# A change to a kernel

A Trainium2 kernel in Tile. Each change is traced through the code before it is run; then its result is given, and at the end why.

## The inputs

From the reference program:

~~~python
D_MODEL = 1024
BATCH = 1
SEQ = 1024
DEPTH = 2
N_MIXERS = 2
N_A_LAYERS = (DEPTH + N_MIXERS - 1) // N_MIXERS
N_B_LAYERS = DEPTH // N_MIXERS
SSM_EXPAND = 2
D_INNER = SSM_EXPAND * D_MODEL
HEAD_DIM = 64
N_HEADS = D_INNER // HEAD_DIM
N_GROUPS = 4
HEADS_PER_GROUP = N_HEADS // N_GROUPS
D_STATE = 128
SSM_CONV = 4
CONV_DIM = D_INNER + 2 * N_GROUPS * D_STATE
D_IN_PROJ = 2 * D_INNER + 2 * N_GROUPS * D_STATE + N_HEADS
CHUNK = 128
DT_MIN = 0.001
DT_MAX = 0.1
CONV_KERNEL = 31
D_FF = -(-8 * D_MODEL // (3 * 256)) * 256
EPS = 1e-5
kernel_name = "hybrid_ssd_conformer_trunk"
_drawn_inputs = setup_inputs
def setup_inputs(seed: int = 0) -> dict:
    key = jax.random.key(seed)
    ks = iter(jax.random.split(key, 40))
    def nrm(shape, scale):
        return jax.random.normal(next(ks), shape, jnp.float32) * scale
    na, nb = N_A_LAYERS, N_B_LAYERS
    x = nrm((BATCH, SEQ, D_MODEL), 1.0)
    u = jax.random.uniform(next(ks), (na, N_HEADS), jnp.float32)
    dt0 = jnp.exp(u * (math.log(DT_MAX) - math.log(DT_MIN)) + math.log(DT_MIN))
    dt0 = jnp.maximum(dt0, 1e-4)
    ssm_dt_bias = dt0 + jnp.log(-jnp.expm1(-dt0))
    ssm_a_log = jnp.log(jax.random.uniform(next(ks), (na, N_HEADS), jnp.float32, 1.0, 16.0))
    return {
        "x": x,
        "ssm_norm": 1.0 + nrm((na, D_MODEL), 0.05),
        "ssm_w_in": nrm((na, D_MODEL, D_IN_PROJ), D_MODEL ** -0.5),
        "ssm_conv_w": nrm((na, SSM_CONV, CONV_DIM), SSM_CONV ** -0.5),
        "ssm_conv_b": nrm((na, CONV_DIM), 0.02),
        "ssm_dt_bias": ssm_dt_bias,
        "ssm_a_log": ssm_a_log,
        "ssm_d": 1.0 + nrm((na, N_HEADS), 0.1),
        "ssm_gate_norm": 1.0 + nrm((na, D_INNER), 0.05),
        "ssm_w_out": nrm((na, D_INNER, D_MODEL), D_INNER ** -0.5),
        "cv_norm": 1.0 + nrm((nb, D_MODEL), 0.05),
        "cv_w_pw1": nrm((nb, D_MODEL, 2 * D_MODEL), D_MODEL ** -0.5),
        "cv_b_pw1": nrm((nb, 2 * D_MODEL), 0.02),
        "cv_dw_w": nrm((nb, CONV_KERNEL, D_MODEL), CONV_KERNEL ** -0.5),
        "cv_dw_b": nrm((nb, D_MODEL), 0.02),
        "cv_ln_g": 1.0 + nrm((nb, D_MODEL), 0.05),
        "cv_ln_b": nrm((nb, D_MODEL), 0.02),
        "cv_w_pw2": nrm((nb, D_MODEL, D_MODEL), D_MODEL ** -0.5),
        "cv_b_pw2": nrm((nb, D_MODEL), 0.02),
        "ffn_norm": 1.0 + nrm((DEPTH, D_MODEL), 0.05),
        "ffn_w_gate": nrm((DEPTH, D_MODEL, D_FF), D_MODEL ** -0.5),
        "ffn_w_up": nrm((DEPTH, D_MODEL, D_FF), D_MODEL ** -0.5),
        "ffn_w_down": nrm((DEPTH, D_FF, D_MODEL), D_FF ** -0.5),
        "final_norm": 1.0 + nrm((D_MODEL,), 0.05),
    }
def setup_inputs(seed=0):
    import zlib
    import numpy as np
    out = dict(_drawn_inputs(seed))
    spreads = {}
    factors = {'cv_norm': 2.73, 'cv_b_pw1': 6.642, 'cv_dw_b': 11.923, 'cv_ln_b': 7.398, 'cv_b_pw2': 4.492}
    for name, (base, spread) in spreads.items():
        noise = np.random.default_rng([zlib.crc32(name.encode()), seed]).standard_normal(out[name].shape)
        drawn = base * np.exp(spread * noise) if base else spread * noise
        out[name] = __import__('jax').numpy.asarray(drawn.astype(out[name].dtype))
    for name, factor in factors.items():
        out[name] = (out[name] * factor).astype(out[name].dtype)
    return out
~~~

## The kernel

This version passes the check below. Parts that the changes do not touch are left out, as marked.

~~~python
from collections import deque
from contextlib import ExitStack
import concourse.bass as bass
import concourse.tile as tile
from concourse import mybir
from concourse.masks import make_identity
F32 = mybir.dt.float32
F32R = mybir.dt.float32r
AF = mybir.ActivationFunctionType
ALU = mybir.AluOpType
AX = mybir.AxisListType
PSUM = bass.MemoryType.PSUM
P = 128
L = 1024
D = 1024
T = 512
KD = D // P
NG = 4
NZ = T // P
DFF = 2816
NF = DFF // P
# ... lines 22 to 39 left out
HT = T // 2
MM = 0.2315
MH = 0.119
class Slots:
    def __init__(self, pool, prefix, n, shape):
        self.pool, self.prefix, self.shape = pool, prefix, shape
        self.free = deque(range(n))
        self.own = {}
        self.cnt = 0
    def new(self, name, dt=F32):
        assert self.free, [x[2] for x in self.own.values()]
        i = self.free.popleft()
        self.cnt += 1
        t = self.pool.tile(self.shape, dt, tag=f"{self.prefix}{i}", name=f"{name}_{self.prefix}{self.cnt}")
        self.own[id(t)] = (i, t, name)
        return t
    def drop(self, *ts):
        for t in ts:
            i = self.own.pop(id(t))[0]
            self.free.append(i)
class Unit:
    def __init__(self, run, load=None, t=0.0, pre=()):
        self.run, self.load, self.t, self.pre, self.then = run, load, t, pre, None
def weave(main, fill):
    out, n, m, j = [], len(main), len(fill), 0
    for i, f in enumerate(main):
        out.append(f)
        want = (i + 1) * m // n
        out += fill[j:want]
        j = want
    return out
def put(q, *at):
    out = []
    for i in range(len(q) + 1):
        for k, units in at:
            if (k if k >= 0 else len(q) + k) == i:
                out += units
        out += q[i:i + 1]
    return out
def at(units, places):
    return [(p, units[i:i + 1] if i < len(places) - 1 else units[i:]) for i, p in enumerate(places)]
class Trunk:
    def __init__(self, ctx, tc, io):
        self.tc, self.nc, self.io = tc, tc.nc, io
        self.cp = ctx.enter_context(tc.tile_pool(name="cp", bufs=1))
        self.wp = ctx.enter_context(tc.tile_pool(name="wp", bufs=1))
        self.ps = ctx.enter_context(tc.tile_pool(name="ps", bufs=1, space=PSUM))
        self.banks(mm=(0, 1, 2, 3), ss=(4, 5, 6, 7))
        self.big = Slots(self.cp, "b", NBIG, [P, 4, T])
        self.half = Slots(self.cp, "x", NHALF, [P, 4, HT])
        self.small = Slots(self.cp, "s", NSMALL, [P, T])
        self.n = 0
        self.weng = None
# ... lines 93 to 95 left out
    def banks(self, **use):
        self.use, self.turn = use, dict.fromkeys(use, 0)
    def bank(self, tag):
        if tag not in self.use:
            tag = "all" if "all" in self.use else "mm"
        i = self.use[tag][self.turn[tag] % len(self.use[tag])]
        self.turn[tag] += 1
        return self.ps.tile([P, T], F32, tag=f"p{i}", name=self.nm(f"p{i}"))
    def bank2(self):
        return self.bank("all")
    def consts(self):
        nc, cp = self.nc, self.cp
# ... lines 108 to 144 left out
    def halves(self):
        nc, cp = self.nc, self.cp
# ... lines 147 to 152 left out
    def warm(self, n):
        acc = self.bank("mm")
        for _ in range(n):
# ... lines 156 to 159 left out
    def split(self, hi, lo, src, eng=None):
        self.nc.scalar.activation(hi, src, AF.Copy)
        (eng or self.nc.vector).tensor_tensor(lo, src, hi.bitcast(F32), ALU.subtract)
    def weight(self, src, kk, cols=P, into=None):
        nc = self.nc
        st = self.wp.tile([P, 8, P], F32, tag="wst", bufs=2, name=self.nm("wst"))
        stv = st.rearrange("p k c -> p (k c)")[:, :kk * cols].rearrange("p (k c) -> p k c", c=cols)
        nc.sync.dma_start(stv, src)
        out = []
        for k0 in range(0, kk, 4):
            n = min(4, kk - k0)
            if into is None:
                hi = self.wp.tile([P, 4, P], F32R, tag="whi", bufs=4, name=self.nm("whi"))
                lo = self.wp.tile([P, 4, P], F32R, tag="wlo", bufs=4, name=self.nm("wlo"))
            else:
                hi, lo = (into[:, i + k0 // 4].rearrange("p (k c) -> p k c", c=P) for i in (0, 2))
            self.split(hi[:, :n, :cols], lo[:, :n, :cols], stv[:, k0:k0 + n], self.weng)
            out += [(hi[:, k, :cols], lo[:, k, :cols]) for k in range(n)]
# ... lines 178 to 184 left out
    def sq_add(self, key, x, pool=False, add=None):
# ... lines 186 to 192 left out
        if key not in self.sums:
            self.sums[key] = self.small.new("ssum")
            square(self.sums[key][:, :w])
            return
        s = self.sums[key][:, :w]
        q = self.small.new("sq")
        square(q[:, :w])
        (add or nc.vector).tensor_tensor(s, s, q[:, :w], ALU.add)
        self.small.drop(q)
    def sqrt_table(self, s):
        self.nc.scalar.activation(self.spare, s[:, :1], AF.Sqrt)
    def rstd_a(self, key, n, tag="ss", nz=NZ):
        nc = self.nc
        s = self.sums.pop(key)
        st = self.bank(tag)
        for z in range(nz):
            nc.tensor.matmul(st[:, z:z + 1], s[:, z * P:(z + 1) * P], self.ones[:, :1], start=True, stop=True)
        self.small.drop(s)
        w = self.cp.tile([P, 16], F32, tag="stat", bufs=3, name=self.nm("stat"))
        v, r, t = w[:, 0:nz], w[:, 4:4 + nz], w[:, 8:8 + nz]
        nc.vector.tensor_scalar(v, st[:, :nz], 1.0 / n, EPS, op0=ALU.mult, op1=ALU.add)
# ... lines 214 to 217 left out
        nc.vector.scalar_tensor_tensor(r, t, 1.5, r, op0=ALU.add, op1=ALU.mult)
        rh = self.cp.tile([P, NZ], F32R, tag="rh", bufs=3, name=self.nm("rh"))[:, :nz]
        nc.vector.tensor_copy(rh, r)
        nc.vector.tensor_tensor(t, r, rh.bitcast(F32), ALU.subtract)
        dg = self.small.new("dgh", F32R), self.small.new("dgl", F32R)
        id4 = self.ident.unsqueeze(1).to_broadcast([P, nz, P])
        for d, x in zip(dg, (rh.bitcast(F32), t)):
            nc.vector.tensor_tensor(d[:, :nz * P].rearrange("p (z l) -> p z l", l=P), id4,
                                    x.unsqueeze(2).to_broadcast([P, nz, P]), ALU.mult)
        return dg
    def rstd_b(self, dg, tag="ss", nz=NZ):
        bc = self.bank(tag)[:, :nz * P]
        for k, d in enumerate(dg):
            self.nc.tensor.matmul(bc, self.onesr, d[:, :nz * P], start=k == 0, stop=k == 1)
        self.small.drop(*dg)
# ... lines 233 to 239 stand in the diff
            st["dg"] = self.rstd_a(("h", b), D)
        def second(d0):
            if d0 == 0:
                st["bc"] = self.rstd_b(st["dg"])
                if keep is not None:
                    nc.scalar.activation(keep, st["bc"], AF.Copy)
# ... lines 246 to 261 stand in the diff
        nc = self.nc
        bigs, u = [], []
        for d in range(KD):
            if d % 4 == 0:
                bigs += [self.big.new("rhi", F32R), self.big.new("rlo", F32R)]
            hi, lo = bigs[-2][:, d % 4], bigs[-1][:, d % 4]
            x, g = self.hv(b)[d], self.pcol(gname, d)
            nc.scalar.activation(hi, x, AF.Copy, scale=g)
            nc.vector.scalar_tensor_tensor(lo, x, g, hi.bitcast(F32), op0=ALU.mult, op1=ALU.subtract)
            self.sq_add(("h", b), x, add=nc.gpsimd if d in (2, 4, 6) else None)
            u.append((hi, lo))
        return u, bigs
    def drop_u(self, b):
        return Unit(lambda: self.big.drop(*self.UB.pop(b)))
    def load_x(self, b):
        for q in range(2):
            t = self.cp.tile([P, 4, T], F32, name=f"h{b}{q}")
            self.h[b].append(t)
            for j in range(4):
                self.nc.sync.dma_start(t[:, j], self.io["xT"][4 * q + j, :, b * T:(b + 1) * T])
# ... lines 282 to 284 left out
    def mixer_setup(self):
        nc = self.nc
        b = self.big
# ... lines 288 to 298 left out
        self.CBM, self.BTOK, self.HT = (self.c_ms[:, i] for i in range(3))
# ... lines 300 to 302 left out
    def dt_path(self, b, u=None, fac=None):
        st = {}
        def load():
            st["w"] = self.weight(self.io["w_dt"], 8, 32)
        def gemm():
            st["acc"] = self.bank("mm")
            self.gemm(st["acc"][:32], st["w"], self.U[b] if u is None else u)
        return [Unit(gemm, load), Unit(lambda: self.dt_pre(b, st["acc"], fac)), Unit(lambda: self.dt_post(b))]
    def dt_pre(self, b, acc, fac):
        nc = self.nc
        raw = self.small.new("dtraw")
        o = PAR_OFF["dt_bias"]
        if fac is not None:
            nc.vector.tensor_tensor(raw[:32], acc[:32], fac[:32], ALU.mult)
            acc = raw
        nc.vector.tensor_scalar(raw[:32], acc[:32], self.par[:32, o:o + 1], None, op0=ALU.add)
        tp = self.bank("ss")
        for z in range(NZ):
            nc.tensor.transpose(tp[:, z * 32:(z + 1) * 32], raw[:32, z * P:(z + 1) * P], self.ident[:32, :32])
        self.small.drop(raw)
        dt = self.dtn = self.dtns[self.ndt % 2]
        self.ndt += 1
        sa, sb = self.small.new("dta"), self.small.new("dtb")
        v, m, e, t = (sa[:, 128 * i:128 * i + 128] for i in range(4))
        t2, p = (sb[:, 128 * i:128 * i + 128] for i in range(2))
        ts, tt, stt = nc.vector.tensor_scalar, nc.vector.tensor_tensor, nc.vector.scalar_tensor_tensor
        nc.vector.tensor_copy(v, tp[:, :128])
        ts(m, v, 0.0, None, op0=ALU.max)
        stt(e, m, -2.0, v, op0=ALU.mult, op1=ALU.add)
        nc.scalar.activation(e, e, AF.Exp)
        ts(t, e, 2.0, None, op0=ALU.add)
        nc.vector.reciprocal(t, t)
        tt(t, t, e, ALU.mult)
        tt(t2, t, t, ALU.mult)
        ts(p, t2, 1.0 / 15, None, op0=ALU.mult)
        for c in (13, 11, 9, 7, 5, 3):
            stt(p, p, 1.0 / c, t2, op0=ALU.add, op1=ALU.mult)
        stt(p, p, 1.0, t, op0=ALU.add, op1=ALU.mult)
        stt(dt, p, 2.0, m, op0=ALU.mult, op1=ALU.add)
        self.small.drop(sa, sb)
    def dt_post(self, b):
        nc, dt = self.nc, self.dtn
        tt, stt = nc.vector.tensor_tensor, nc.vector.scalar_tensor_tensor
# ... lines 346 to 398 left out
        W = {}
# ... lines 400 to 425 left out
    def ssd(self, i):
# ... lines 427 to 433 left out
        st = {}
        tt = nc.vector.tensor_tensor
# ... lines 436 to 438 left out
        first = lambda z: b == 0 and z == 0
        last = lambda z: b == 1 and z == NZ - 1
# ... lines 441 to 449 left out
        def A(z):
# ... lines 451 to 477 left out
        def decay(z):
            w = slice(z * P, (z + 2) * P)
            for a in range(2):
                eb = self.bank("ss")
                for j in range(2):
                    gp = slice(32 * g, 32 * g + 8)
# ... lines 484 to 487 left out
                nc.scalar.activation(self.c_em[:, 2 + a], eb, AF.Copy)
        def C(z):
            XS, SZ = self.XS[i], self.SZ[i]
            EB = self.EB[:, :, z % 2]
            if not first(z):
                O = self.bank("ss")
                for j in range(4):
                    nc.tensor.matmul(O[:, zs(j)], H[:, zs(j)], CT[:, zs(z)], start=True, stop=True)
                tt(EB, EB, r4(O), ALU.mult)
            Y = self.bank("ss")
            for q in range(2):
                E = st.pop(("m", z, q))
# ... lines 500 to 504 left out
            if not last(z):
                S = self.bank("ss")
                nc.tensor.matmul(S, self.BTOK[:, zs(z)], self.XDD[z % 2], start=True, stop=True)
                if first(z):
                    nc.scalar.activation(H, S, AF.Copy)
                else:
                    nc.gpsimd.tensor_tensor(r8(self.HT), r8(H), head(self.et, z), ALU.mult)
                    tt(H, self.HT, S, ALU.add)
            if not first(z):
                tt(EB, EB, r4(Y), ALU.add)
            for j in range(4):
                src = Y[:, zs(j)] if first(z) else EB[:, j]
                nc.vector.scalar_tensor_tensor(EB[:, j], XS[:, j, zs(z)], self.pcol("dskip", 4 * g + j), src,
                                               op0=ALU.mult, op1=ALU.add)
            tt(SZ[:, :, zs(z)], SZ[:, :, zs(z)], EB, ALU.mult)
            if z == 0:
                self.sums["g", i] = self.small.new("gsum")
            sq = self.small.new("gsq")
            nc.scalar.activation(r4(sq), SZ[:, :, zs(z)], AF.Square, scale=0.5)
            nc.vector.tensor_reduce(self.sums["g", i][:, zs(z)], sq.rearrange("p (j l) -> p l j", l=P),
                                    axis=AX.X, op=ALU.add)
            self.small.drop(sq)
        def t1():
            self.big.drop(self.XS.pop(i))
            st["dg"] = self.rstd_a(("g", i), 512)
        def t2():
            SZ = self.SZ.pop(i)
            bc = self.rstd_b(st["dg"])
            yh, yl = self.big.new("yh", F32R), self.big.new("yl", F32R)
            for j in range(4):
                nc.vector.scalar_tensor_tensor(SZ[:, j], SZ[:, j], self.gh[:, 4 * g + j:4 * g + j + 1], bc,
                                               op0=ALU.mult, op1=ALU.mult)
                self.split(yh[:, j], yl[:, j], SZ[:, j])
            self.big.drop(SZ)
            self.YN[i] = (yh, yl)
        steps = [prep, lambda: A(0), lambda: (B(0), decay(0)), lambda: A(1)]
        for z in range(NZ):
            steps.append(lambda z=z: (C(z), decay(2)) if z == 1 else C(z))
            if z + 1 < NZ:
                steps.append(lambda z=z: B(z + 1))
            if z + 2 < NZ:
                steps.append(lambda z=z: A(z + 2))
        return [Unit(f) for f in steps + [t1, t2]]
    def w_out(self, i):
        b, g = divmod(i, NG)
        W = {}
        def load(d):
            W[d] = self.weight(self.io["w_out"][8 * g + d], 4)
        def run(d):
            yh, yl = self.YN[i]
            acc = self.bank("mm")
            self.gemm(acc, W.pop(d), [(yh[:, j], yl[:, j]) for j in range(4)])
            h = self.hv(b)[d]
            self.nc.vector.tensor_tensor(h, h, acc, ALU.add)
            if g == NG - 1:
                self.sq_add(("h", b), h)
            if d == KD - 1:
                self.big.drop(yh, yl)
# ... lines 563 to 577 stand in the diff
            self.split(v[:, :4], v[:, 4:], x)
# ... lines 579 to 632 stand in the diff
            for (wh, wl), (xh, xl) in zip(W.pop(wn), self.TU[b][un]):
                for x, y in ((wl, xh), (wh, xl), (wh, xh)):
                    nc.tensor.matmul(to, x, y, start=n == 0 and not more, stop=n == 11, skip_group_check=True)
                    n += 1
# ... lines 637 to 672 stand in the diff
        def hl(b, f):
            t = hid[b][f // 2]
            return t[:, f % 2], t[:, 2 + f % 2]
        def load_gu(f, s):
            p, m = divmod(f0 + f, 2)
            W[f, s] = self.weight(self.io["w_gu"][l, p, s, :, 2 * m:2 * m + 2].rearrange("p a k c -> p (a k) c"), 8)
        def gu(f, s):
            w = W.pop((f, s))
            for b in blocks:
                W["acc", b, s] = self.bank2()
                self.gemm(W["acc", b, s], w, self.U[b])
            if s == 0:
                return
            for b in blocks:
                if f % 2 == 0:
                    hid[b].append(self.big.new("hid", F32R))
                t = self.small.new("sg")
                nc.scalar.activation(t, W.pop(("acc", b, 0)), AF.Silu)
# ... lines 691 to 710 stand in the diff
        def dn(d, c, part):
            w = W["d", d]
            if d == 1 and done:
                self.sqrt_table(self.sums[("h", done[0]) + part])
            for b in blocks:
                acc = self.bank2()[:, c]
                self.gemm(acc, w, [tuple(x[:, c] for x in hl(b, f)) for f in range(nf)])
                h = self.hv(b)[d][:, c]
                nc.vector.tensor_tensor(h, h, acc, ALU.add)
                if b in done:
                    self.sq_add(("h", b) + part, h)
# ... lines 722 to 751 stand in the diff
        nc = self.nc
        W = {}
        def load(j, s):
            W[j, s] = self.weight(self.io["w_pw1"][j, :, s], 8)
        def run(j, s):
            W["acc", s] = self.bank2()
            self.gemm(W["acc", s], W.pop((j, s)), self.U[b])
            if s == 0:
                return
            if j % 3 == 0:
                self.ci.append(self.big.new("ci"))
            x = self.cin(j)
            dst = x[:, HALO:]
            if b == 1:
                nc.gpsimd.tensor_copy(x[:, :HALO], self.halo[:, j])
            t = self.small.new("sig")
            nc.scalar.activation(t, W.pop(("acc", 1)), AF.Sigmoid, bias=self.pcol("b_pw1", 8 + j))
            nc.vector.scalar_tensor_tensor(dst, W.pop(("acc", 0)), self.pcol("b_pw1", j), t, op0=ALU.add, op1=ALU.mult)
            self.small.drop(t)
            if b == 0:
                nc.gpsimd.tensor_copy(self.halo[:, j], x[:, T:])
            if j == 7:
                self.big.drop(*self.UB.pop(b))
        return [Unit(lambda j=j, s=s: run(j, s), lambda j=j, s=s: load(j, s), 24 * MM)
                for j in range(8) for s in range(2)]
    def conv31(self, b, delay):
        nc, tc = self.nc, self.tc
        def tile_(j):
            keep = tc.cur_priority
            tc.cur_priority = keep + delay
            if j % 4 == 0:
                self.co[b].append(self.big.new("co"))
# ... lines 784 to 786 left out
            acc = self.bank("cv")
            nc.vector.tensor_scalar(acc, x[:, HALO:], w(0), self.pcol("dw_b", j), op0=ALU.mult, op1=ALU.add)
            for s in range(1, 31):
                if b == 0:
                    nc.vector.scalar_tensor_tensor(acc[:, s:], x[:, HALO:TW - s], w(s), acc[:, s:], op0=ALU.mult, op1=ALU.add)
                else:
                    nc.vector.scalar_tensor_tensor(acc if s < 30 else c, x[:, HALO - s:TW - s], w(s), acc,
                                                   op0=ALU.mult, op1=ALU.add)
            if b == 0:
                nc.scalar.activation(c, acc, AF.Copy)
            if j == 7:
                self.big.drop(*self.ci)
                self.ci = []
            tc.cur_priority = keep
        return [Unit(lambda j=j: tile_(j)) for j in range(8)]
    def cnorm(self, b):
        nc = self.nc
        st = {}
        cs = lambda: [self.co[b][j // 4][:, j % 4] for j in range(8)]
        def total():
            s = st["s"] = self.small.new("msum")
            c = cs()
            nc.vector.tensor_tensor(s, c[0], c[1], ALU.add)
            for x in c[2:]:
                nc.vector.tensor_tensor(s, s, x, ALU.add)
        def center(j0):
            if j0 == 0:
                st["mu"] = self.bank2()
                nc.tensor.matmul(st["mu"], self.ones, st["s"], start=True, stop=True)
                self.small.drop(st["s"])
            for c in cs()[j0:j0 + 4]:
                nc.vector.scalar_tensor_tensor(c, st["mu"], -1.0 / D, c, op0=ALU.mult, op1=ALU.add)
                self.sq_add(("c", b), c)
        def first():
            st["dg"] = self.rstd_a(("c", b), D)
        def second(j0):
            if j0 == 0:
                st["bc"] = self.rstd_b(st["dg"])
                self.LU[b], self.LB[b], st["c"] = [], [], cs()
            bigs = self.LB[b]
            for j in range(j0, j0 + 2):
                c = st["c"][j]
                if j % 4 == 0:
                    bigs += [self.big.new("lh", F32R), self.big.new("ll", F32R)]
                nc.vector.tensor_tensor(c, c, st["bc"], ALU.mult)
                nc.scalar.activation(c, c, AF.Silu, scale=self.pcol("ln_g", j), bias=self.pcol("ln_b", j))
                hi, lo = bigs[-2][:, j % 4], bigs[-1][:, j % 4]
                self.split(hi, lo, c)
                self.LU[b].append((hi, lo))
                if j % 4 == 3:
                    self.big.drop(self.co[b][j // 4])
        return ([Unit(total)] + [Unit(lambda j=j: center(j)) for j in (0, 4)] + [Unit(first)]
                + [Unit(lambda j=j: second(j)) for j in range(0, 8, 2)])
    def pw2(self, b):
        nc = self.nc
        W = {}
        def load(d):
            W[d] = self.weight(self.io["w_pw2"][d], 8)
        def run(d):
            acc = self.bank2()
            self.gemm(acc, W.pop(d), self.LU[b])
            h = self.hv(b)[d]
            nc.vector.scalar_tensor_tensor(h, acc, self.pcol("b_pw2", d), h, op0=ALU.add, op1=ALU.add)
            self.sq_add(("h", b), h)
            if d == KD - 1:
                self.big.drop(*self.LB[b])
        return [Unit(lambda d=d: run(d), lambda d=d: load(d), 24 * MM) for d in range(KD)]
    def final(self, b, part=()):
        nc = self.nc
        st = {}
        n = T // 2 if part else T
        t0 = part[0] if part else 0
        def first():
            st["dg"] = self.rstd_a(("h", b) + part, D, nz=n // P)
        def second():
            bc = self.rstd_b(st["dg"], nz=n // P)
            for d in range(KD):
                h = self.hv(b)[d][:, t0:t0 + n]
                nc.vector.scalar_tensor_tensor(h, h, self.pcol("final", d), bc, op0=ALU.mult, op1=ALU.mult)
                nc.sync.dma_start(self.io["yT"][d, :, b * T + t0:b * T + t0 + n], h)
        return [Unit(first), Unit(second)]
# ... lines 868 to 874 stand in the diff
        self.mixer_setup()
        fac = self.small.new("fac")
        raw = []
        dt = self.dt_path(0, raw, fac)
        early, ip = self.in_proj(0, raw, fac)
        dt[0].load()
        self.load_x(0)
        self.warm(10)
        early[0].load()
        u, rb = self.raw_u(0, "ssm_norm")
        self.halves()
        raw += u
        nu = self.norm_u(0, "ssm_norm", 0, fac, (0, 1, 3, 5, 7))
        dt[0].load = early[0].load = None
        q = dt[:1] + nu + early + [call(lambda: self.big.drop(*rb))] + dt[1:] + [call(self.selects)] + ip[:NR]
        q += [call(lambda: self.small.drop(fac))] + ip[NR:]
        q += [call(self.load_x, 1)]
        for i in range(8):
            wo = self.w_out(i - 1) if i else []
            post = []
            if i == 3:
                dtp = self.dt_path(1)
                ip = self.in_proj(4)
                n1 = self.norm_u(1, "ssm_norm")
                fill = [self.drop_u(0)] + put(wo, *at(n1, (0, 2, 3, 4, 6))) + dtp[:1] + ip[:1] + dtp[1:2] + ip[1:]
                post = dtp[2:]
            elif i < 7:
                ip = self.in_proj(i + 1)
                fill = ([call(self.x_sums, 1)] if i == 2 else []) + ip[:3] + wo + ip[3:]
            else:
                ag, ad = self.ffn(0, 18, 4, [0])
# ... lines 906 to 917 stand in the diff
        q += put(c[:2], *at(n0, (0, 1))) + [call(self.phase, 6, nc.gpsimd)]
        for j in range(8):
            q += p1[2 * j:2 * j + 2] + (cv[j:j + 1] if j < 4 else [])
# ... lines 921 to 930 stand in the diff
        q += put(c[:2], *at(n1, (0, 1))) + [call(self.phase, 6, nc.gpsimd)]
        for j in range(8):
            q += p1[2 * j:2 * j + 2] + (cv[j:j + 1] if j < 4 else [])
# ... lines 934 to 949 stand in the diff
    def emit(self, q):
        loads = [k for k, u in enumerate(q) if u.load]
        done = 0
        begin, early = 0.0, []
        for k, u in enumerate(q):
            early += [(begin - lead, fn) for lead, fn in u.pre]
            u.begin = begin
            begin += u.t
        early.sort(key=lambda x: x[0])
        def ahead(fn):
            keep = self.tc.cur_priority
            self.tc.cur_priority = keep - BOOST
            fn()
            self.tc.cur_priority = keep + (self.tc.cur_priority - keep + BOOST)
        for k, u in enumerate(q):
            while early and early[0][0] <= u.begin + 1e-6:
                ahead(early.pop(0)[1])
            while done < len(loads) and (loads[done] <= k or (sum(1 for x in loads[:done] if x >= k) < 1 + AHEAD
                                                              and q[loads[done]].begin < u.begin + 14)):
                ahead(q[loads[done]].load)
                done += 1
            u.run()
            if u.then:
                u.then()
def build(nc, tc, io):
    with ExitStack() as ctx:
        Trunk(ctx, tc, io).run()
def layout(inputs):
    import numpy as np
    f = {k: np.asarray(v) for k, v in inputs.items()}
    cols = lambda v: v.reshape(-1, P).T
    def tiles(w, k):
        return w.reshape(k, P, -1, P).transpose(2, 1, 0, 3)
    pieces = {
# ... lines 984 to 986 left out
        "gate": cols(f["ssm_gate_norm"][0]),
# ... lines 988 to 995 left out
        "ffn_norm": f["ffn_norm"].reshape(16, P).T,
# ... lines 997 to 1000 left out
    a = {"par": np.concatenate([pieces[n] for n, _ in _PAR], axis=1)}
    a["xT"] = f["x"][0].T.reshape(KD, P, L)
# ... lines 1003 to 1010 left out
    a["w_out"] = wo.reshape(32, P, 4, P)
    gu = np.stack([f["ffn_w_gate"].reshape(2, 8, P, NF, P), f["ffn_w_up"].reshape(2, 8, P, NF, P)], axis=0)
    gu = gu.reshape(2, 2, 2, 4, P, NF // 2, 2, P)
    a["w_gu"] = gu.transpose(1, 5, 0, 4, 6, 2, 3, 7).reshape(2, NF // 2, 2, P, 4, 4, P)
# ... lines 1015 to 1018 left out
def kernel(**inputs):
# ... lines 1020 to 1023 left out
    io = {}
    for name, a in arrays.items():
        io[name] = nc.dram_tensor(name, a.shape, mybir.dt.from_np(a.dtype), kind="ExternalInput").ap()
    io["yT"] = nc.dram_tensor("yT", (KD, P, L), F32, kind="ExternalOutput").ap()
    with tile.TileContext(nc) as tc:
        build(nc, tc, io)
    r = _run(nc, [arrays], core_ids=[0])
    return r.results[0]["yT"].reshape(D, L).T.reshape(1, L, D)
~~~

## The check

Each version is built for the chip and then run in the instruction-level simulator with its race detector on. The run must end, and the outputs must be finite and agree with the reference within bounds. A version can fail by a data race, a semaphore race, a deadlock, NaN or inf, wrong values, a read of memory that it has not written, or a refusal by the build. The simulator fills memory that was never written with NaN and refuses most reads of bytes that still belong to an earlier tile. Tile gives a tile its slot at its first write; tiles of one tag take their slots in the order in which the code first writes them, while other ready work may be reordered; a deadlock over slots is found when the kernel is built.

## Change 1, to the kernel above

~~~diff
--- before.py
+++ after.py
@@ -233,7 +233,7 @@
         return bc
     def hv(self, b):
         return [self.h[b][d // 4][:, d % 4] for d in range(KD)]
-    def norm_u(self, b, gname, g0=0, keep=None, pool=()):
+    def norm_u(self, b, gname, g0=0, keep=None, pool=(), whole=False):
         nc = self.nc
         st = {}
         def first():
@@ -246,16 +246,19 @@
                 if b in self.UB:
                     self.big.drop(*self.UB.pop(b))
                 self.U[b], self.UB[b] = [], []
+                if whole:
+                    self.RU[b] = [self.big.new("ru"), self.big.new("ru")]
             bigs = self.UB[b]
             for d in range(d0, d0 + 2):
                 if d % 4 == 0:
                     bigs += [self.big.new("uhi", F32R), self.big.new("ulo", F32R)]
                 hi, lo = bigs[-2][:, d % 4], bigs[-1][:, d % 4]
-                t = self.small.new("un")
+                t = self.RU[b][d // 4][:, d % 4] if whole else self.small.new("un")
                 nc.vector.scalar_tensor_tensor(t, self.hv(b)[d], self.pcol(gname, g0 + d), st["bc"],
                                                op0=ALU.mult, op1=ALU.mult)
                 self.split(hi, lo, t, nc.gpsimd if d in pool else None)
-                self.small.drop(t)
+                if not whole:
+                    self.small.drop(t)
                 self.U[b].append((hi, lo))
         return [Unit(first)] + [Unit(lambda d=d: second(d)) for d in range(0, KD, 2)]
     def raw_u(self, b, gname):
@@ -563,15 +566,15 @@
         return [Unit(lambda d=d: run(d), lambda d=d: load(d)) for d in range(KD)]
     def sums_u(self, b):
         nc = self.nc
-        st = {}
         tt, stt = nc.vector.tensor_tensor, nc.vector.scalar_tensor_tensor
-        lo, hi = slice(0, HT), slice(HT, T)
-        def join():
-            st["R"] = [self.big.new("rs"), self.big.new("rs")]
-            for q, r in enumerate(st["R"]):
-                h, l = self.UB[b][2 * q:2 * q + 2]
-                nc.gpsimd.tensor_tensor(r, h.bitcast(F32), l.bitcast(F32), ALU.add)
-            self.TU[b], self.TB[b] = {}, []
+        lo, hi = slice(HT, T), slice(0, HT)
+        f32 = lambda x: x.bitcast(F32)
+        def join(q):
+            if q == 0:
+                self.RU[b] = [self.big.new("ru"), self.big.new("ru")]
+            h, l = self.UB[b][2 * q:2 * q + 2]
+            for j in (slice(0, 2), slice(2, 4)):
+                tt(self.RU[b][q][:, j], f32(h[:, j]), f32(l[:, j]), ALU.add)
         def keep(name, x):
             t = self.big.new("tu", F32R)
             v = t.rearrange("p a (x y) -> p (a x) y", y=HT)
@@ -579,54 +582,57 @@
             self.TU[b][name] = [(v[:, k], v[:, 4 + k]) for k in range(4)]
             self.TB[b].append(t)
         def first():
-            r0, r1 = st["R"]
+            r0, r1 = self.RU[b]
+            self.TU[b], self.TB[b] = {}, []
             tt(r0[:, :, lo], r0[:, :, lo], r0[:, :, hi], ALU.subtract)
-            nc.gpsimd.tensor_tensor(r0[:, :, hi], r0[:, :, hi], r1[:, :, hi], ALU.subtract)
+            tt(r0[:, :, hi], r0[:, :, hi], r1[:, :, hi], ALU.subtract)
             stt(r1[:, :, hi], r0[:, :, lo], -1.0, r1[:, :, hi], op0=ALU.mult, op1=ALU.subtract)
+            keep("t2", r1[:, :, hi])
+        def second():
+            r0, r1 = self.RU[b]
+            keep("n3", r0[:, :, hi])
             tt(r1[:, :, lo], r1[:, :, lo], r1[:, :, hi], ALU.add)
             keep("t4", r1[:, :, lo])
-        def second():
-            r0, r1 = st["R"]
-            keep("n3", r0[:, :, hi])
-            keep("t2", r1[:, :, hi])
-            keep("t1", r0[:, :, lo])
-            self.big.drop(r0, r1)
-            for name, k0, c in (("b11", 0, lo), ("b21", 4, lo), ("b22", 4, hi)):
+            self.big.drop(r1)
+        def last():
+            r0, (uh, ul) = self.RU.pop(b)[0], self.UB[b][:2]
+            self.split(uh[:, :, hi], ul[:, :, hi], r0[:, :, lo])
+            self.big.drop(r0)
+            for name, k0, c in (("b11", 0, lo), ("t1", 0, hi), ("b21", 4, lo), ("b22", 4, hi)):
                 self.TU[b][name] = [(h[:, c], l[:, c]) for h, l in self.U[b][k0:k0 + 4]]
-        return [Unit(join), Unit(first), Unit(second)]
-    def seven(self, b, src, name, done):
+        return [Unit(lambda q=q: join(q)) for q in range(2) if b not in self.whole] + [
+            Unit(first), Unit(second), Unit(last)]
+    def seven(self, b, src, done):
         nc = self.nc
         W, A = {}, {}
         tt, add, sub = nc.vector.tensor_tensor, ALU.add, ALU.subtract
-        flat = lambda x: x.rearrange("p k c -> p (k c)")
         def fetch():
             W["q"] = self.big.new("wq")
-            nc.sync.dma_start(W["q"].rearrange("p a t -> p (a t)"), src.rearrange("p a k c -> p (a k c)"))
+            nc.sync.dma_start(W["q"], src.rearrange("p a k c -> p a (k c)"))
         def sums():
             q, s = W["q"], self.big.new("ws")
             W["s"] = s
-            a21 = q[:, 2:3].to_broadcast([P, 2, T])
-            nc.gpsimd.tensor_tensor(s[:, 0:2], q[:, 0:4:3], a21, add)
-            nc.gpsimd.tensor_tensor(s[:, 2], q[:, 0], s[:, 1], add)
-            nc.gpsimd.tensor_tensor(s[:, 3], q[:, 1], s[:, 2], add)
-        def pair(n0, n1, x):
+            tt(s[:, 1:3], q[:, 0:4:3], q[:, 2:3].to_broadcast([P, 2, T]), add)
+            tt(s[:, 0], q[:, 0], s[:, 2], add)
+            tt(s[:, 3], q[:, 1], s[:, 0], add)
+        def pair(n0, n1, x, last):
             w = self.big.new("wh", F32R)
             self.split(w[:, 0:2], w[:, 2:4], x)
             for i, n in enumerate((n0, n1)):
                 W[n] = [tuple(w[:, i + o, k * P:(k + 1) * P] for o in (0, 2)) for k in range(4)]
-            W["big", n1] = w
-        def w1():
-            pair("a11", "a22", W["q"][:, 0:4:3])
-        def w2():
+            W["big", last] = w
+        def wa():
+            pair("a11", "a12", W["q"][:, 0:2], "a12")
+        def wb():
+            pair("s2", "s3", W["s"][:, 0:2], "s3")
             hi = self.wp.tile([P, 4, P], F32R, tag="whi", bufs=4, name=self.nm("whi"))
             lo = self.wp.tile([P, 4, P], F32R, tag="wlo", bufs=4, name=self.nm("wlo"))
-            self.split(flat(hi), flat(lo), W["q"][:, 1])
-            W["a12"] = [(hi[:, k], lo[:, k]) for k in range(4)]
+            flat = lambda x: x.rearrange("p k c -> p (k c)")
+            self.split(flat(hi), flat(lo), W["q"][:, 3])
+            W["a22"] = [(hi[:, k], lo[:, k]) for k in range(4)]
             self.big.drop(W.pop("q"))
-        def w3():
-            pair("s3", "s1", W["s"][:, 0:2])
-        def w4():
-            pair("s2", "s4", W["s"][:, 2:4])
+        def wc():
+            pair("s1", "s4", W["s"][:, 2:4], "s4")
             self.big.drop(W.pop("s"))
         def product(wn, un, to, more=False):
             n = 0
@@ -637,36 +643,37 @@
             if ("big", wn) in W:
                 self.big.drop(W.pop(("big", wn)))
         def p1():
-            for n in "abcd":
-                A[n] = self.bank2()
-            product("a11", "b11", A["a"][:, :HT])
+            a, c = self.bank("gs"), self.bank("gs")
+            A["a"], A["e"], A["c"] = a[:, :HT], c[:, :HT], c[:, HT:]
+            product("a11", "b11", A["a"])
             A["s"] = self.small.new("vw")
-            A["v"], A["w"] = A["s"][:, :HT], A["s"][:, HT:]
-            nc.scalar.activation(A["v"], A["a"][:, :HT], AF.Copy)
+            A["v"], A["u"] = A["s"][:, :HT], A["s"][:, HT:]
+            nc.scalar.activation(A["v"], A["a"], AF.Copy)
+        def p2():
+            product("a12", "b21", A["e"])
+            A["x"] = self.half.new("hx")
+            tt(A["x"][:, 1], A["v"], A["e"], add)
+        def p6():
+            product("s2", "t2", A["a"], True)
+            nc.scalar.activation(A["u"], A["a"], AF.Copy)
+        def p7():
+            product("s3", "n3", A["c"])
+        def p5():
+            product("s1", "t1", A["a"], True)
+            nc.scalar.activation(A["v"], A["a"], AF.Copy)
+            tt(A["x"][:, 2], A["c"], A["v"], sub)
+        def p3():
+            product("s4", "b22", A["a"], True)
+            done(A["a"], (A["x"],))
         def p4():
-            product("a22", "t4", A["b"][:, HT:])
-        def p7():
-            product("s3", "n3", A["c"][:, :HT])
-        def p6():
-            product("s2", "t2", A["b"][:, :HT])
-            tt(A["v"], A["v"], A["b"][:, :HT], add)
-            tt(A["w"], A["c"][:, :HT], A["v"], sub)
-        def p5():
-            product("s1", "t1", A["d"][:, :HT])
-            A["x"] = self.half.new("hx")
-            tt(A["x"][:, 3], A["w"], A["d"][:, :HT], sub)
-        def p2():
-            product("a12", "b21", A["a"][:, :HT], True)
-            tt(A["x"][:, 2], A["w"], A["b"][:, HT:], add)
-        def p3():
-            product("s4", "b22", A["d"][:, :HT], True)
-            tt(A["x"][:, 1], A["v"], A["d"][:, :HT], add)
+            product("a22", "t4", A["c"], True)
+            tt(A["x"][:, 3], A["c"], A["u"], sub)
             self.small.drop(A.pop("s"))
-            done(A["a"][:, :HT], A["x"])
+            done(None, (A["x"],))
         t = 12 * MH
-        return [Unit(p1, t=t, pre=((14, fetch), (9, sums), (4.5, w1))), Unit(p4, t=t),
-                Unit(p7, t=t, pre=((4.5, w3),)), Unit(p6, t=t, pre=((4.5, w4),)), Unit(p5, t=t),
-                Unit(p2, t=t, pre=((4.5, w2),)), Unit(p3, t=t)]
+        return {1: Unit(p1, t=t, pre=((12, fetch), (4.5, wa))), 2: Unit(p2, t=t),
+                6: Unit(p6, t=t, pre=((9, sums), (4.5, wb))), 7: Unit(p7, t=t),
+                5: Unit(p5, t=t, pre=((4.5, wc),)), 3: Unit(p3, t=t), 4: Unit(p4, t=t)}
     def ffn(self, l, f0, nf, blocks, done=(), halves=False, fast=False):
         nc = self.nc
         hid, W = {b: [] for b in blocks}, {}
@@ -691,20 +698,23 @@
                 nc.vector.tensor_tensor(t, t, W.pop(("acc", b, 1)), ALU.mult)
                 self.split(*hl(b, f), t)
                 self.small.drop(t)
-        def gate(f, c11, x):
-            W["x", f] = x
-            nc.scalar.activation(x[:, 0], c11, AF.Silu)
-            nc.scalar.activation(x[:, 1:], x[:, 1:], AF.Silu)
-        def up(f, c11, y):
-            b = blocks[0]
-            x = W.pop(("x", f))
-            nc.vector.tensor_tensor(x[:, 0], x[:, 0], c11, ALU.mult)
+        def gate(f, quarter, rest):
+            x = W["x", f] = rest[0]
+            if quarter is not None:
+                nc.scalar.activation(x[:, 0], quarter, AF.Silu)
+            else:
+                nc.scalar.activation(x[:, 1:], x[:, 1:], AF.Silu)
+        def up(f, quarter, rest):
+            b, y = blocks[0], rest[0]
+            x = W["x", f]
+            if quarter is not None:
+                nc.vector.tensor_tensor(x[:, 0], x[:, 0], quarter, ALU.mult)
+                return
             nc.vector.tensor_tensor(x[:, 1:], x[:, 1:], y[:, 1:], ALU.mult)
             t = self.big.new("hid", F32R)
             hid[b].append(t)
-            xv = x.rearrange("p (m n) c -> p m (n c)", n=2)
-            self.split(t[:, 0:2], t[:, 2:4], xv)
-            self.half.drop(x, y)
+            self.split(t[:, 0:2], t[:, 2:4], x.rearrange("p (m n) c -> p m (n c)", n=2))
+            self.half.drop(W.pop(("x", f)), y)
         def load_dn(d):
             keep = self.big.new("wdn", F32R) if halves else None
             W["d", d] = self.weight(self.io["w_dn"][l, d, :, f0:f0 + nf], nf, into=keep)
@@ -722,30 +732,52 @@
                 if d == KD - 1 and c.stop == T:
                     self.big.drop(*hid[b])
         cuts = [(slice(c, c + HT), (c,)) for c in (0, HT)] if halves else [(slice(0, T), ())]
+        t = 3 * nf * (MH if halves else MM) * len(blocks)
+        dns = [Unit(lambda d=d, c=c: dn(d, *c), (lambda d=d: load_dn(d)) if c is cuts[0] else None, t)
+               for c in cuts for d in range(KD)]
         if fast:
-            gus = []
-            for f in range(0, nf, 2):
-                for s, fn in enumerate((gate, up)):
-                    src = self.io["w_gu"][l, (f0 + f) // 2, s]
-                    gus += self.seven(blocks[0], src, (f, s), lambda c, x, f=f, fn=fn: fn(f, c, x))
-        else:
-            gus = [Unit(lambda f=f, s=s: gu(f, s), lambda f=f, s=s: load_gu(f, s), 24 * MM * len(blocks))
-                   for f in range(nf) for s in range(2)]
-        t = 3 * nf * (MH if halves else MM) * len(blocks)
-        return gus, [Unit(lambda d=d, c=c: dn(d, *c), (lambda d=d: load_dn(d)) if c is cuts[0] else None, t)
-                     for c in cuts for d in range(KD)]
-    def chain(self, *parts, free=None, hold=0):
-        if free is not None:
-            parts[-1][0][-1].then = lambda: self.big.drop(*self.UB.pop(free), *self.TB.pop(free, ()))
+            return [self.seven(blocks[0], self.io["w_gu"][l, (f0 + f) // 2, s], lambda *a, f=f, fn=fn: fn(f, *a))
+                    for f in range(0, nf, 2) for s, fn in enumerate((gate, up))], dns
+        return [Unit(lambda f=f, s=s: gu(f, s), lambda f=f, s=s: load_gu(f, s), 24 * MM * len(blocks))
+                for f in range(nf) for s in range(2)], dns
+    def chain(self, *parts):
         out = list(parts[0][0])
         for (_, dn), nxt in zip(parts, parts[1:] + (None,)):
-            if nxt:
-                n = len(dn) - (hold if nxt is parts[-1] else 0)
-                k = 7 if len(nxt[0]) % 7 == 0 else 2
-                out += nxt[0][:k] + dn[:n] + nxt[0][k:] + dn[n:]
-            else:
-                out += dn
+            out += nxt[0][:2] + dn + nxt[0][2:] if nxt else dn
         return out
+    def chain7(self, *parts, free, hold, lag=4, gap=2):
+        first, parts = (parts[:1], parts[1:]) if not isinstance(parts[0][0][0], dict) else ((), parts)
+        seq = [(u, None) for u in first[0][0]] if first else []
+        todo = [[len(seq), list(first[0][1])]] if first else []
+        prev = None
+        for k, (hps, dn) in enumerate(parts):
+            for n, hp in enumerate(hps):
+                if prev is None:
+                    seq += [(hp[i], None) for i in (1, 2, 6, 7)]
+                else:
+                    h, end = prev
+                    seq += [(h[5], None), (hp[1], None), (hp[2], None), (h[3], None), (hp[6], None), (h[4], end),
+                            (hp[7], None)]
+                prev = hp, (dn if n == len(hps) - 1 else None)
+        h, end = prev
+        seq += [(h[5], None), (h[3], None), (h[4], None)]
+        seq[-1][0].then = lambda: self.big.drop(*self.UB.pop(free), *self.TB.pop(free))
+        out, since = [], 0
+        for k, (u, dn) in enumerate(seq):
+            out.append(u)
+            since += 1
+            if dn:
+                todo.append([k + lag, list(dn)])
+            tail = k in (len(seq) - 4, len(seq) - 3)
+            if todo and k >= todo[0][0] and (tail or (since >= gap and len(todo[0][1]) > (
+                    hold if todo[0][1][-1] is parts[-2][1][-1] else 0))):
+                out.append(todo[0][1].pop(0))
+                since = 0
+                if not todo[0][1]:
+                    todo.pop(0)
+        for _, x in todo:
+            out += x
+        return out + end
     def cin(self, j):
         return self.ci[j // 3].rearrange("p a t -> p (a t)")[:, j % 3 * TW:(j % 3 + 1) * TW]
     def pw1(self, b):
@@ -868,7 +900,8 @@
     def run(self):
         nc = self.nc
         self.h = {0: [], 1: []}
-        self.U, self.UB, self.TU, self.TB, self.sums, self.LU, self.LB = {}, {}, {}, {}, {}, {}, {}
+        self.U, self.UB, self.TU, self.TB, self.RU, self.sums, self.LU, self.LB = ({} for _ in range(8))
+        self.whole = set()
         self.ci, self.co = [], {0: [], 1: []}
         call = lambda f, *a: Unit(lambda: f(*a))
         self.consts()
@@ -906,12 +939,12 @@
                 fill = [self.drop_u(1)] + put(wo, *at(self.norm_u(0, "ffn_norm"), (2, 4, 5, 6, 8))) + ag[:6]
             q += weave(self.ssd(i), fill) + post
         q += [Unit(lambda: self.big.drop(*self.mix_bigs)), call(self.phase, 8)]
-        q += ag[6:] + put(weave(self.w_out(7), ad), *at(self.sums_u(0), (1, 2, 4)))
+        fast = lambda *a, **k: self.ffn(*a, fast=True, **k)
+        su = self.sums_u(0)
+        q += ag[6:] + put(weave(self.w_out(7), ad), *at(su, (1, 3, 5, 8, 16)))
         n1 = self.norm_u(1, "ffn_norm")
-        fast = lambda *a, **k: self.ffn(*a, fast=True, **k)
-        c = self.chain(fast(0, 0, 4, [0]), fast(0, 4, 4, [0]), fast(0, 8, 4, [0]), fast(0, 12, 4, [0]),
-                       fast(0, 16, 2, [0], [0]), free=0, hold=8)
-        q += put(c, *at(n1, (-16, -14, -12, -10, -8)))
+        c = self.chain7(fast(0, 0, 6, [0]), fast(0, 6, 6, [0]), fast(0, 12, 4, [0]), fast(0, 16, 2, [0], [0]), free=0, hold=5)
+        q += [call(self.phase7)] + put(c, *at(n1, (-11, -9, -7, -5, -3))) + [call(self.phase, 8)]
         n0 = self.norm_u(0, "cv_norm")
         p1, cv = self.pw1(0), self.conv31(0, 1000)
         c = self.chain(self.ffn(0, 8, 7, [1]), self.ffn(0, 15, 7, [1]))
@@ -921,10 +954,10 @@
         ln, p2 = self.cnorm(0), self.pw2(0)
         q += cv[4:] + put(c[2:], *at(ln, (-10, -9, -8, -6, -4, -3, -2, -1)))
         q += [call(self.phase, 8)]
-        q += put(p2, *at(self.sums_u(1), (1, 2, 3)))
+        q += put(p2, *at(self.sums_u(1), (2, 3, 4, 5, 6)))
         n0 = self.norm_u(0, "ffn_norm", 8)
-        c = self.chain(fast(0, 0, 4, [1]), fast(0, 4, 4, [1], [1]), free=1, hold=8)
-        q += put(c, *at(n0, (-16, -14, -12, -10, -8)))
+        c = self.chain7(fast(0, 0, 6, [1]), fast(0, 6, 2, [1], [1]), free=1, hold=6)
+        q += [call(self.phase7)] + put(c, *at(n0, (-13, -11, -9, -7, -5))) + [call(self.phase, 8)]
         n1 = self.norm_u(1, "cv_norm")
         p1, cv = self.pw1(1), self.conv31(1, 1200)
         c = self.chain(self.ffn(1, 0, 7, [0]), self.ffn(1, 7, 7, [0]))
@@ -934,16 +967,19 @@
         ln, p2 = self.cnorm(1), self.pw2(1)
         q += cv[4:] + put(c[2:], *at(ln, (-10, -9, -8, -6, -4, -3, -2, -1)))
         q += [call(self.phase, 8)]
-        q += put(p2, *at(self.sums_u(0), (1, 2, 3)))
-        n1 = self.norm_u(1, "ffn_norm", 8)
-        c = self.chain(fast(1, 14, 4, [0]), fast(1, 18, 4, [0], [0]), free=0, hold=8)
-        q += put(c, *at(n1, (-16, -14, -12, -10, -8)))
+        self.whole = {1}
+        q += put(p2, *at(self.sums_u(0), (2, 3, 4, 5, 6)))
+        n1 = self.norm_u(1, "ffn_norm", 8, whole=True)
+        c = self.chain7(fast(1, 14, 6, [0]), fast(1, 20, 2, [0], [0]), free=0, hold=5)
+        q += [call(self.phase7)] + put(c, *at(n1, (-13, -11, -9, -7, -5)))
         f0, f1, f2 = self.final(0), self.final(1, (0,)), self.final(1, (HT,))
-        c = self.chain(self.ffn(1, 0, 2, [1]), fast(1, 2, 4, [1]), fast(1, 6, 4, [1]), fast(1, 10, 4, [1]),
-                       fast(1, 14, 4, [1]), fast(1, 18, 4, [1], [1], True), free=1, hold=1)
-        su = self.sums_u(1)
-        q += put(c, (0, f0[:1]), (1, f0[1:] + su[:1]), (2, su[1:2]), (3, su[2:]), (-7, f1[:1]), (-5, f1[1:])) + f2
+        c = self.chain7(self.ffn(1, 0, 2, [1]), fast(1, 2, 6, [1]), fast(1, 8, 6, [1]), fast(1, 14, 4, [1]),
+                        fast(1, 18, 4, [1], [1], True), free=1, hold=4)
+        q += put(c, *at(self.sums_u(1), (1, 2, 4)), (2, f0[:1]), (3, f0[1:]), (-7, f1[:1]), (-5, f1[1:])) + f2
         self.emit(q)
+    def phase7(self):
+        self.banks(gs=(0, 1, 2, 3), ss=(4,), all=(5, 6, 7))
+        self.weng = None
     def phase(self, n, weng=None):
         self.banks(all=tuple(range(n)), cv=tuple(range(n, 8)))
         self.weng = weng
~~~

### Trace

1. Hunks in order.
 - `norm_u` gains `whole`: it keeps the normalised block in two big slots `RU[b]`.
 - `sums_u` swaps `lo`/`hi`, splits its work into `join(q)`, `first`, `second`, `last`, and stores t1 over the u tiles.
 - `seven` reorders the weight sums, pairs and products, and uses two "gs" banks per product set.
 - `gate`/`up` take a quarter, then the rest.
 - `ffn` returns dicts when fast. `chain` is simplified and `chain7` is new.
 - `run` re-splits the FFN parts and adds `phase7`, with banks gs=0..3, ss=4, all=5..7.

2. Sign algebra of the activations. Now `lo = slice(HT, T)`, so b11=r0[lo], b12=r0[hi], b21=r1[lo], b22=r1[hi].
 `first` makes r0lo = b11-b12 (t1), r0hi = b12-b22 (n3) and r1hi = -(b11-b12)-b22 = b12-b11-b22 (t2). `second` makes r1lo = b21+r1hi (t4).
 Each subtraction reads its operands before they are overwritten: b22 is used by n3 and then by t2. n3 is kept before r0 is dropped in `last`.

3. Weights. `w_gu` is transposed to (m, khalf), so q = a11, a12, a21, a22. The sums are s[1]=a11+a21 (s3), s[2]=a22+a21 (s1), s[0]=a11+s1 (s2), s[3]=a12+s2 (s4). `wb` takes s[0:2] as "s2","s3" and `wc` takes s[2:4] as "s1","s4". The names match.

4. Products. Write p1=a11·b11, p2=a12·b21, and so on.
 - x1 = p1+p2 = a11b11+a12b21, which is row half 0, columns `lo` = HT:T. The view `"p (m n) c -> p m (n c)"` puts x1 at m=0 and the second column half. Correct.
 - Bank a after p1, p6, p5 and p3 is the sum p1+p6+p5+p3. Terms in a11: b11+t2+0+b22 = b12. In a12: b22. In a21: t2+t1+b22 = 0. In a22: the same, 0. The result is a11b12+a12b22, for columns 0:HT, put in x0. Correct.
 - x2 = p7-(p1+p6+p5). a11: n3-b11-t2 = 0. a12: 0. a21: n3-t2-t1 = b12. a22: -t2-t1 = b22. That is m=1, columns 0:HT. Correct.
 - x3 = p7+p4-(p1+p6). a11: n3-b11-t2 = 0. a21: n3-t2 = b11. a22: t4-t2 = b21. That is m=1, columns HT:T. Correct.

5. Written bits. Do `e` and `c`, halves of one bank, clear each other? p2 starts e and p7 starts c. The Trainium skill's PSUM page says a starting matmul clears bits over the whole 2 KiB bank, not data. e is complete and needs no further accumulation when p7 starts, and p4 adds to c with no start in that bank in between.
 Could p7 be moved before p2? `tt(A["x"][:, 1], A["v"], A["e"], add)` reads that bank on VectorE between them, and same-bank accesses by two engines are serialised. In bank a, p1 alone starts. Closed.

6. Staged reads. `A["u"]` copies a after p6 and before p5 writes it. `A["v"]` is read in p2 and then rewritten in p5. Each VectorE op has one PSUM operand: e, c or the quarter.

7. Bank rotation. Each set takes two gs banks: 0,1, then 2,3, then 0,1. In `chain7` a steady trip is h5, n1, n2, h3, n6, h4, n7. The third set's p1 comes after the first set's p4, so the reused banks are finished. With ss=(4,), `rstd_a`'s bank is read before `rstd_b` takes it again. `gu` holds at most two accumulators of three.

8. Weight lifetimes. The pair a11/a12 is dropped at "a12" (order 1,2), s2/s3 at "s3" (6,7) and s1/s4 at "s4" (5,3). Preloads: fetch at p1-12, wa at p1-4.5, sums at p6-9, wb at p6-4.5, wc at p5-4.5. p1 precedes p6 by at least 2.8, so sums follows fetch, wb follows wa and pops q last, and wc pops s after wb.

9. a22 sits in `whi`/`wlo`, bufs=4, from wb until h4. About five `dn` units may fall between, at two tiles each for nf=6, so a fifth tile is written in code before a22 is read. Is there a cycle? p4 needs c, which x2 reads after p5, and p5 needs the `wc` pair. None of these uses a `dn` weight directly. The one indirect path is a big slot freed by the eighth `dn`. Its load is issued ahead of its run, which tends to place it before this a22. The slot and AHEAD counts are left out. No cycle is shown.

10. In-place t1: `self.split(uh[:, :, hi], ul[:, :, hi], r0[:, :, lo])` destroys b12. Who still needs the full U? In the last chain, `self.ffn(1, 0, 2, [1])` reads `self.U[1]` in seq[0..3]. `todo` starts at k>=4, so no `dn` intervenes, and `last` is put at 4, after all four. The first use has `ag[6:]` before `su`. The other two follow the slow chains of that block. b11, b21 and b22 are untouched.

11. `whole`. `sums_u(1)` of the last chain is built after `self.whole = {1}`, giving three units for places (1, 2, 4). The preceding `sums_u(0)` gives five for (2..6). The earlier calls see an empty set. `RU[1][d // 4][:, d % 4]` is written for all eight d by `norm_u` before `first` reads it.

12. `gate`/`up`. Gate p3 fills x0 and p4 applies Silu to x1..3. Up p3 multiplies x0, then p4 the rest, leaving y0 unread. p3 precedes p4 in both the steady and the tail order. x is fully written before the `hid` split.

13. Parts cover the FFN. Layer 0 block 0: 0-6, 6-12, 12-16, 16-18, plus 18-22 slow. Layer 0 block 1: 0-6, 6-8, 8-22. Layer 1 block 0: 0-14, 14-20, 20-22. Layer 1 block 1: 0-2, 2-8, 8-14, 14-18, 18-22. All reach 22.

14. `chain7` tail, two-wide last part. The previous part's `dn` joins at len-12 and is eligible from len-8. Pops at len-8, -6, -4 and -3 leave four, then eight `end` units. A norm at -11 or later comes after `then` drops UB and TB. At -13 only `first` of the norm runs, which needs small slots. For -11 as first place, its `second` units come later still. In the last chain `end` has sixteen units; f1 at -7 follows all eight first-half units, so its sums are complete.

15. Slots. A next gate's `hx` (n2) is taken before h4 drops x and y, so three half slots are live where the old order held two. Two `vw` slots also overlap. `assert self.free` would stop the build if NHALF were 2. NHALF, NBIG and NSMALL are left out and unchanged. Big use changes both ways: three hid tiles per part instead of two, but three TB tiles instead of four.

16. Forecast. The arithmetic, written bits, bank turns and lifetimes all close. The riskiest new access is the t1 overwrite of U, closed by the place 4 in `at(self.sums_u(1), (1, 2, 4))`. The remaining risk is a slot count in unseen constants, first the third `hx` (a build refusal), then a cycle over `whi`. Neither follows from printed lines, so a pass is the more likely result.

Verdict before the run: it passes the check (chance of passing: 74 in 100).

### Result

The version passed the check. It also gave the right result on a Trainium2 chip.

## Why change 1 passed

A near version deadlocked:

~~~text
DeadlockException: Deadlock detected!
Tile p5_1326_10781 (needed by I-10782, InstMatmult from kernel.py::183) is waiting for a slot of tag 'p5' of pool 'ps' (bufs=1); all of that tag's slots are held by p5_1317_10723.
Tile un_s215_10859 (needed by I-10860, InstTensorScalarPtr from kernel.py::257) is waiting for a slot of tag 's2' of pool 'cp' (bufs=1); all of that tag's slots are held by sq_s210_10806.
Tile sq_s218_10892 (needed by I-10893, InstActivation from kernel.py::192) is waiting for a slot of tag 's4' of pool 'cp' (bufs=1); all of that tag's slots are held by sq_s213_10833.
[cut]
~~~

From that version to this one:

~~~diff
--- before.py
+++ after.py
@@ -979,5 +979,5 @@
         self.emit(q)
     def phase7(self):
-        self.banks(gs=(0, 1, 2, 3, 4), all=(5, 6, 7))
+        self.banks(gs=(0, 1, 2, 3), ss=(4,), all=(5, 6, 7))
         self.weng = None
     def phase(self, n, weng=None):
~~~

The easiest place to break is the bank that holds a norm's broadcast. `rstd_b` writes `st["bc"]` once, and four `second` units read it. `*at(n1, (-11, -9, -7, -5, -3))` spreads those units, with two `dn` units between each pair, so six `dn` banks are taken while `bc` is live. `ss=(4,)` gives `bc` bank 4, while `dn` turns over 5, 6 and 7 only.

The near version has no "ss" entry. `tag = "all" if "all" in self.use else "mm"` then sends `bc` into the same three banks. The third `dn` after it asks for the bank of `bc` again, and the last readers of `bc` come later in the code.

The message fits this. `p5_1326_10781`, needed by a matmul, waits for `p5_1317_10723`, likely `bc`. An `un` tile, written by the operation that reads `bc`, waits for an `sq` tile in `s2`, so the release cannot come. Which `sq` consumer closes the circle is cut off.

The deciding rule, that a one-buffer tag is granted in the code's order of first writes, comes from the task's statement of Tile. The message shows it in force.

The trace in hindsight. The forecast was right. Step 7 came nearest: it noted `ss=(4,)` and that "`rstd_a`'s bank is read before `rstd_b` takes it again". It did not follow `bc` across the six later `dn` units, which is the risk the near version shows. Step 16 ranked the t1 overwrite first instead; step 10 closes that one soundly.



Steps 9 and 15 rested on left-out slot counts and AHEAD. The result settles both: the build found room for the third `hx` and no cycle over `whi`. The near version's `s2` and `s4` waits accompany the bank wait; this version, which differs from it only in the banks, builds.

To carry over. When a change interleaves units that share a broadcast PSUM tile with units that rotate banks, count the banks taken between its write and its last read, and resolve each tag through its fallback. If the count reaches the rotation's length and the tile's remaining reads wait on work behind the unit that asks for its bank again, the build deadlocks; a bank outside the rotation avoids that.
